# A change to a kernel

A Trainium2 kernel in raw Bass. Each change is traced through the code before it is run; then its result is given, and at the end why.

## The inputs

From the reference program:

~~~python
D_MODEL = 1024
BATCH = 1
SEQ = 256
DEPTH = 2
GRID_W = 64
CTX_LEN = 256
D_FF = 2816
FFN_RES = 0.5
N_MOD = 9
RMS_EPS = 1e-6
NA_HEADS = 8
NA_HEAD_DIM = 64
NA_WIDTH = NA_HEADS * NA_HEAD_DIM
NA_KH = 8
NA_KW = 16
SC_WIDTH = D_MODEL // 2
AB_IN = 3 * NA_WIDTH + 3 * SC_WIDTH
AB_OUT = NA_WIDTH + SC_WIDTH
HY_WIDTH = D_MODEL
HY_EMB = 33
HY_BANDS = (HY_EMB - 1) // 2
HY_FFN = 64
HY_TARGET = 1e-2
HY_FAST_PCT = 0.3
HY_SLOW_PCT = 1.5
N_EVEN = (DEPTH + 1) // 2
N_ODD = DEPTH // 2
kernel_name = 'hybrid_na_shortconv_hyena_dit'
_drawn_inputs = setup_inputs
def setup_inputs(seed: int = 0) -> dict:
    key = jax.random.key(seed)
    ks = jax.random.split(key, 26)
    f32 = jnp.float32
    nrm = lambda k, shape: jax.random.normal(k, shape, f32)
    lin = lambda k, shape, fan_in: nrm(k, shape) * fan_in ** -0.5
    return {
        'x': nrm(ks[0], (BATCH, SEQ, D_MODEL)),
        'c': nrm(ks[1], (BATCH, D_MODEL)),
        'ctx': nrm(ks[2], (BATCH, CTX_LEN, D_MODEL)),
        'c_ctx': nrm(ks[3], (D_MODEL,)),
        'w_mod': 0.5 * lin(ks[4], (DEPTH, D_MODEL, N_MOD * D_MODEL), D_MODEL),
        'b_mod': 0.02 * nrm(ks[5], (DEPTH, N_MOD * D_MODEL)),
        'norm_g': 1.0 + 0.05 * nrm(ks[6], (DEPTH, 6, D_MODEL)),
        'ffn_w_gate': lin(ks[7], (DEPTH, 2, D_MODEL, D_FF), D_MODEL),
        'ffn_w_up': lin(ks[8], (DEPTH, 2, D_MODEL, D_FF), D_MODEL),
        'ffn_w_down': lin(ks[9], (DEPTH, 2, D_FF, D_MODEL), D_FF),
        'ab_w_in': lin(ks[10], (N_EVEN, D_MODEL, AB_IN), D_MODEL),
        'na_rpb': 0.1 * nrm(ks[11], (N_EVEN, NA_HEADS, 2 * NA_KH - 1, 2 * NA_KW - 1)),
        'sc_conv_w': lin(ks[12], (N_EVEN, 3, SC_WIDTH), 3),
        'ab_w_out': lin(ks[13], (N_EVEN, AB_OUT, D_MODEL), AB_OUT),
        'hy_w_in': lin(ks[14], (N_ODD, D_MODEL, 3 * HY_WIDTH), D_MODEL),
        'hy_short_w': lin(ks[15], (N_ODD, 3, 3 * HY_WIDTH), 3),
        'hy_f_w1': lin(ks[16], (N_ODD, HY_EMB, HY_FFN), HY_EMB),
        'hy_f_b1': 0.02 * nrm(ks[17], (N_ODD, HY_FFN)),
        'hy_f_w2': lin(ks[18], (N_ODD, HY_FFN, HY_FFN), HY_FFN),
        'hy_f_b2': 0.02 * nrm(ks[19], (N_ODD, HY_FFN)),
        'hy_f_w3': lin(ks[20], (N_ODD, HY_FFN, HY_FFN), HY_FFN),
        'hy_f_b3': 0.02 * nrm(ks[21], (N_ODD, HY_FFN)),
        'hy_f_w4': lin(ks[22], (N_ODD, HY_FFN, 2 * HY_WIDTH), HY_FFN),
        'hy_sin_freq': 1.0 + 0.1 * nrm(ks[23], (N_ODD, HY_FFN)),
        'hy_bias': 0.5 * nrm(ks[24], (N_ODD, HY_WIDTH)),
        'hy_w_out': lin(ks[25], (N_ODD, HY_WIDTH, D_MODEL), HY_WIDTH),
    }
def setup_inputs(seed=0):
    import zlib
    import numpy as np
    out = dict(_drawn_inputs(seed))
    spreads = {}
    factors = {'na_rpb': 31.813,
     'hy_f_b1': 5.879,
     'hy_f_b2': 5.167,
     'hy_f_b3': 6.319,
     'ctx': 8.0,
     'c_ctx': 5.461}
    for name, (base, spread) in spreads.items():
        noise = np.random.default_rng([zlib.crc32(name.encode()), seed]).standard_normal(out[name].shape)
        drawn = base * np.exp(spread * noise) if base else spread * noise
        out[name] = __import__('jax').numpy.asarray(drawn.astype(out[name].dtype))
    for name, factor in factors.items():
        out[name] = (out[name] * factor).astype(out[name].dtype)
    return out
~~~

## The kernel

This version passes the check below. Parts that the changes do not touch are left out, as marked.

~~~python
import math
from contextlib import ExitStack
import numpy as np
import concourse.bass as bass
from concourse import mybir
F32 = mybir.dt.float32
F32R = mybir.dt.float32r
ACT = mybir.ActivationFunctionType
ALU = mybir.AluOpType
AX = mybir.AxisListType
P = 128
D = 1024
T = 256
KT = D // P
# ... lines 15 to 17 left out
HEADS = 8
DH = 64
GRID_W = 64
# ... lines 21 to 44 left out
LAT, CTX = 0, 1
AHEAD = 4
DUAL_TURNS = 6
# ... lines 48 to 53 left out
JOB_L = [AHEAD, 20, 28, 34]
# ... lines 55 to 67 left out
NORMS = [(PRE, 0, LAT, 0, 0, 1), (PRE, 0, CTX, 0, 0, 1),
# ... lines 69 to 75 left out
NTH = [sum(n[0] == NORMS[q][0] for n in NORMS[:q]) for q in range(len(NORMS))]
HI_ORDER = (2, 0, 1, 3, 6, 4, 5, 7)
# ... lines 78 to 84 left out
S_SHORT = S_CONV + 12
# ... lines 86 to 99 left out
def mod_count(layer, block, stream):
    t = COLS.index((layer, block, 1, stream))
    return t // 2 + 1 if t < BATCH_0[0] else AHEAD + sum(t >= t0 for t0 in BATCH_0[:3])
def is_gate(job):
    return job[1] in GATE_NORM
def job_row(job):
    return next(batch.index(job) for batch in BATCHES if job in batch)
def program(nc, wstream, wmod, cvec_in, bmod, gate_rows, small, x_in, ctx_in, rpb, mask_in, ident_in, turn_in, zfeat, fw1, fw2,
            fw3, fw4, fcols, window_in, dft_in, out):
# ... lines 109 to 114 stand in the diff
            return ctx.enter_context(nc.semaphore(name))
# ... lines 116 to 122 stand in the diff
        cvec = sb("cvec", [P, KT, 2])
        bm = sb("bm", [P, len(COLS) * 4])
        mod = sb("mod", [P, len(COLS) * 4])
        row_sb = sb("row_sb", [WIDE, 512])
        one_in = sb("one_in", [P, 2 * WIDE - 1])
        hot = sb("hot", [P, WIDE], F32R)
        sm = sb("sm", [P, S_COLS])
        coef = sb("coef", [P, len(NORMS), KT])
        pad = sb("pad", [P, 8])
        x_lat = sb("x_lat", [P, 2, D])
        both_hi = sb("h_hi", [P, KT, 2, T], F32R)
        both_lo = sb("h_lo", [P, KT, 2, T], F32R)
# ... lines 135 to 141 stand in the diff
        rstd = sb("rstd", [P, 2 * len(NORMS)])
        diag = sb("diag", [P, 2, P])
        gate_keep = [sb("gate_keep0", [P, D])[:, :], sb("gate_keep1", [P, D])[:, :]]
        ones_mat = sb("ones_mat", [P, P], F32R)
        gated = sb("gated", [P, 2, T])
        act = sb("act", [P, 2, T])
        act_hi = sb("act_hi", [P, 2, T], F32R)
        act_lo = sb("act_lo", [P, 2, T], F32R)
# ... lines 150 to 157 stand in the diff
            v = area[:, at[0]:at[0] + n]
            at[0] += n
            assert at[0] <= 13312
            letters = "abc"[:len(shape)]
            if len(shape) == 1:
                return v
            return v.rearrange(f"p ({' '.join(letters)}) -> p {' '.join(letters)}",
                               **{c: s for c, s in zip(letters, shape)})
        x_ctx = take(2, D)
        act_ctx = take(FT, T)
# ... lines 168 to 175 stand in the diff
        gates = take(3, T)
# ... lines 177 to 182 stand in the diff
        k_s = take(2, D)
        y_f = take(4, D)
# ... lines 185 to 190 stand in the diff
        sin_r = x0[:, 2, :]
        hid = x0[:, 3, :]
        zf = x0[:, 4, :]
        fw = x0[:, 5, :]
# ... lines 195 to 204 left out
        stats = sb("stats", [P, 4, 4])
        acc = ps("acc", [P, 4, 512])
        gu = ps("gu", [P, 2, 512])
        job_p = ps("job_p", [P, 512])
        mean_p = ps("mean_p", [P, 512])
        def region(i):
            return gu[:, i % 2, 0:T]
        def y_tile(t):
            return acc[:, 2 * t:2 * t + 2, :].rearrange("p a b -> p (a b)")
        def columns_of(q, kt):
            bank = [gu[:, 0, :], gu[:, 1, :], mean_p[:, :], gu[:, 0, :]][kt // 2] if q == 3 else acc[:, kt // 2, :]
            return bank[:, (kt % 2) * T:(kt % 2) * T + T]
        def product_b(i):
            return wm[:, 2 * i:2 * i + 2, :]
        def tap_buffer(idx):
            return conv[:, idx % 4, :] if idx < 16 else x0[:, idx - 16, :]
        def inverse_bank(c):
            return [job_p, mean_p][c % 2][:, 0:T]
# ... lines 223 to 231 stand in the diff
        gemv, colsum, mod_ready = sem("gemv_step"), sem("colsum_done"), sem("mod_ready")
        const_in, x_landed, ctx_landed, bias_in = sem("const_in"), sem("x_landed"), sem("ctx_landed"), [sem(f"bias_in{i}") for i in range(4)]
        filt_in, dft_landed = sem("filt_in"), sem("dft_landed")
        made = sem("constants_made")
        c_landed = sem("c_landed")
        alt_landed = [sem("wm_alt_landed0"), sem("wm_alt_landed1")]
        wm_used, row_out, cols_done = sem("wm_used"), sem("row_out"), sem("cols_done")
        total_split, total_done = sem("total_hi_done"), sem("total_lo_done")
        gate_in = [sem(f"gate_in{i}") for i in range(6)]
        gate_free, gate_ready = sem("gate_bank_free"), sem("gate_ready")
        y_done, y_copied, xt_copied = sem("y_done"), sem("y_copied"), sem("xt_copied")
        cs_ready = sem("cs_ready")
        ss_done, root_done, rstd_done = sem("ssum_done"), sem("root_done"), sem("rstd_done")
        coef_done, z_done, x_upd = sem("coef_done"), sem("z_done"), sem("x_updated")
        diag_done, hp_done, zt_done = sem("diag_done"), sem("columns_done"), sem("zt_done")
        hh_done, h_ready = sem("hh_done"), sem("h_ready")
        silu_done, act_mul, act_hi_done, act_lo_done = sem("silu_done"), sem("act_mul"), sem("act_hi_done"), sem("act_lo_done")
        proj_out, conv_step = sem("proj_out"), sem("conv_step")
# ... lines 250 to 256 stand in the diff
        tr_done, un_out, uf_done, yf_step = sem("tr_done"), sem("un_out"), sem("uf_done"), sem("yf_step")
        inv_done, inv_step = sem("inv_done"), sem("inv_step")
        stored = sem("stored")
        X = [x_lat, x_ctx]
        block = ctx.enter_context(nc.Block())
        @block.sync
        def _(sp):
# ... lines 264 to 270 left out
            sp.dma_start(ident[:, :], ident_in).then_inc(const_in, 16)
            sp.dma_start(turn[:, :], turn_in).then_inc(const_in, 16)
# ... lines 273 to 296 left out
        def _(pool):
            def load_job(l, used=None, count=None, dst=wm, sems=wm_landed):
                for part_ in range(4):
                    if used is not None:
                        pool.wait_ge(used, count(part_))
                    src = wmod[l] if isinstance(l, int) else wmod[bass.ds(l, 1)].rearrange("a p k n -> p (a k) n")
                    pool.dma_start(dst[:, 2 * part_:2 * part_ + 2, :],
                                   src[:, 2 * part_:2 * part_ + 2, :]).then_inc(sems[part_ // 2], 16)
            def steps_before(l):
# ... lines 306 to 312 stand in the diff
                    q0 = (r % 2) * GRID_W
                    dst = bias[q0:q0 + GRID_W, h % 4, r // 2, :].rearrange("p (y k) -> p y k", y=ROWS)
                    pool.dma_start(dst, src).then_inc(bias_in[h % 4], 16)
            def mask_bias(h):
                pool.wait_ge(bias_in[h % 4], 64 * (h // 4 + 1))
                v = bias[:, h % 4, :, :].rearrange("p t (y k) -> p (t y) k", y=ROWS)
                nc.gpsimd.tensor_tensor(v, v, mask[:, :].unsqueeze(1).to_broadcast([P, 2 * ROWS, GRID_W]),
                                        ALU.add).then_inc(masked, 1)
            def load_gate(layer, block_, streams=(LAT,)):
                g = GATE_OF[layer, block_]
                for s in streams:
                    pool.dma_start(gate_tile[layer, block_, s],
                                   bass.AP(gate_rows.tensor, gate_rows.offset + 2 * D * g, [[0, P], [1, D]])).then_inc(gate_in[g], 16)
            def load_gain(layer, block_):
                g = GATE_OF[layer, block_]
                pool.dma_start(z_tok[:, GATE_SLOT[g], :],
                               bass.AP(gate_rows.tensor, gate_rows.offset + 2 * D * g + D, [[0, P], [1, D]])).then_inc(gate_in[g], 16)
            load_job(0)
            load_job(1, dst=wm_alt, sems=alt_landed)
            load_job(2, wm_used, lambda part_: 1 + part_ // 2)
            load_job(3, wm_used, lambda part_: 3 + part_ // 2, wm_alt, alt_landed)
            load_job(AHEAD, wm_used, lambda part_: 5 + part_ // 2)
            load_gate(0, 2, (LAT, CTX))
            pool.wait_ge(h_ready, 16)
            load_gain(0, 2)
            with pool.Fori(1, DUAL_TURNS) as i:
                load_job(i + AHEAD, gemv, lambda part_: i * 16 + (2 * part_ - 6))
            pool.wait_ge(gate_ready, 4)
# ... lines 341 to 347 stand in the diff
            for h in range(4):
                load_bias(h)
            for h in range(4):
                mask_bias(h)
# ... lines 352 to 357 stand in the diff
            pool.dma_start(fw[0:HY_FFN, 64:128], fw2).then_inc(filt_in, 16)
            pool.dma_start(fw[0:HY_FFN, 128:192], fw3).then_inc(filt_in, 16)
            pool.dma_start(fc[0:HY_FFN, :], fcols).then_inc(filt_in, 16)
            pool.dma_start(dft, dft_in).then_inc(dft_landed, 16)
# ... lines 362 to 366 left out
            with pool.Fori(JOB_L[1] + 1, JOB_L[2] + 1) as l:
# ... lines 368 to 373 left out
            pool.wait_ge(inv_done, KT)
# ... lines 375 to 380 left out
        def _(a):
            def split_hi(u, phase, first=False):
                turn = u * 16 if isinstance(u, int) else None
                if isinstance(u, int):
                    a.wait_ge(landed[u % RAW], 16 * (u // RAW + 1))
                else:
                    base, i = u.base, u.i
                    a.wait_ge(landed[base % RAW], i * 32 + 16 * (base // RAW + 1))
                if not first:
                    a.wait_ge(pe_done, at_unit(u, -RING + 1))
                nc.scalar.activation(whi[:, phase % RING, :], raw[:, phase % RAW, :], ACT.Copy).then_inc(hi_done, 1)
# ... lines 392 to 401 left out
            def square(q, t):
# ... lines 403 to 407 left out
                elif kind == POST:
                    if t == 0:
                        a.wait_ge(y_done, NTH[q] + 1)
                    else:
                        a.wait_ge(pe_done, Y_END[NTH[q]])
# ... lines 413 to 415 left out
                else:
                    a.wait_ge(x_upd, 2 * NTH[q - 1] + t + 1)
# ... lines 418 to 420 left out
                nc.scalar.activation(root[:, i:i + 1], ssum[:, i:i + 1], ACT.Sqrt, bias=eps[:, 0:1],
                                     scale=1.0 / D).then_inc(root_done, 1)
            def h_his(q, kts=HI_ORDER):
                p = NTH[q]
                _, layer, stream, _, shift, _ = NORMS[q]
                for kt in kts:
                    col = mod_column(layer, shift, stream, kt)
                    if q == 0 or kt // 2 % 2 == 0:
                        a.wait_ge(zt_done, scaled(q, kt))
                        nc.scalar.activation(h_hi[stream][:, kt, :], z[:, kt, :], ACT.Copy).then_inc(hh_done, 1)
                        continue
                    a.wait_ge(coef_done, p + 1)
                    a.wait_ge(mod_ready, mod_count(layer, shift, stream))
                    if q == 1 and kt == kts[0]:
                        a.wait_ge(h_ready, KT)
                    a.wait_ge(hp_done, 4 * p + kt // 2 + 1)
                    nc.scalar.activation(z[:, kt, :], columns_of(q, kt), ACT.Identity, bias=mod[:, col:col + 1],
                                         scale=coef[:, p, kt:kt + 1])
                    nc.scalar.activation(h_hi[stream][:, kt, :], columns_of(q, kt), ACT.Identity, bias=mod[:, col:col + 1],
                                         scale=coef[:, p, kt:kt + 1]).then_inc(hh_done, 1)
# ... lines 441 to 451 left out
            def job_hi(j):
# ... lines 453 to 455 left out
                nc.scalar.activation(total_hi[:, :], part[:, :], ACT.Copy).then_inc(total_split, 1)
            def gate_silu(n, s):
                nc.scalar.activation(gated[:, s, :], gu[:, s, 0:T], ACT.Silu).then_inc(silu_done, 1)
            def act_his(n, s):
                a.wait_ge(act_mul, n + 1)
                nc.scalar.activation(act_hi[:, s, :], act[:, s, :], ACT.Copy).then_inc(act_hi_done, 1)
# ... lines 462 to 474 left out
            def context_his(ft, s, u):
# ... lines 476 to 478 left out
                nc.scalar.activation(act_hi[:, s, :], src, ACT.Copy).then_inc(act_hi_done, 1)
            def copy_y(t):
# ... lines 481 to 484 left out
                nc.scalar.activation(z_tok[:, t, :], y_tile(t), ACT.Copy).then_inc(y_copied, 1)
            def both_turn(u, n, ft, t, last=False):
                for k in range(6):
# ... lines 488 to 499 left out
                    if k in (1, 3):
                        a.wait_ge(act_mul, 2 * s + n + 1)
                        nc.scalar.activation(act_hi[:, s, :], act[:, s, :], ACT.Copy).then_inc(act_hi_done, 1)
# ... lines 503 to 516 left out
            def row(l):
# ... lines 518 to 520 left out
                nc.scalar.activation(row_sb[0:2, :], [job_p, gu[:, 0, :]][l % 2][0:2, :], ACT.Copy).then_inc(row_out, 1)
            def batch_rows(b):
                last = [job for jobs in JOBS for job in jobs].index(BATCHES[b][-1])
                a.wait_ge(colsum, last + 1)
                a.wait_ge(cols_done, AHEAD + b)
                nc.scalar.activation(row_sb[:, :], job_p[0:WIDE, :], ACT.Copy).then_inc(row_out, 1)
# ... lines 527 to 552 left out
            beside = {0: lambda: square(2, 0), 1: lambda: (square(2, 1), batch_rows(0)), 5: lambda: square(3, 0),
                      6: lambda: square(3, 1), 9: lambda: h_his(3, (0, 1)), 10: lambda: h_his(3, (2, 3)),
                      11: lambda: h_his(3, (4, 5)), 13: lambda: h_his(3, (6, 7))}
            for ft in range(FT):
                if ft + 2 < FT:
                    context_his(ft + 2, ft % 2, Unit(U_CD + ft + 2))
                split(Unit(U_CD + ft + RING))
                if ft in beside:
                    beside[ft]()
# ... lines 562 to 578 stand in the diff
                if idx in beside:
                    beside[idx]()
            def exps(h):
                for t in range(2):
# ... lines 583 to 586 left out
                    nc.scalar.activation(prob[:, i % 4, :], scores(i), ACT.Exp, bias=stats[:, i % 4, 1:2],
                                         accum_out=stats[:, i % 4, 2:3]).then_inc(p_exp, 1)
# ... lines 589 to 596 left out
            for t in range(4):
                nc.scalar.activation(v_n[:, t, :], acc[:, t, :], ACT.Copy).then_inc(proj_out, 1)
            for h in range(HEADS):
                for t in range(2):
                    i = 2 * h + t
                    a.wait_ge(pt_done, i + 1)
                    if h >= 2:
                        a.wait_ge(pv_done, h - 1)
                    nc.scalar.activation(prob_t[h % 2][:, :, t * P:(t + 1) * P],
                                         acc[:, t, :].rearrange("p (k q) -> p k q", k=4),
# ... lines 607 to 612 stand in the diff
                        nc.scalar.activation(m_hi[:, 4 + c, :], conv_b[:, c, :], ACT.Copy).then_inc(m_half, 1)
            for c in range(6):
                split(Unit(U_ABO + c + RING))
            load_table(ACT.Sqrt)
# ... lines 617 to 646 left out
            def mixed_hi(c):
                a.wait_ge(inv_step, 2 * c + 2)
                nc.scalar.activation(m_hi[:, c, :], conv[:, c % 4, :], ACT.Copy).then_inc(m_half, 1)
            for idx in range(24):
# ... lines 651 to 654 left out
                nc.scalar.activation(tap_buffer(idx), region(idx), ACT.Copy,
                                     scale=sm[:, S_SHORT + 24 + j:S_SHORT + 25 + j]).then_inc(hy_act, 1)
# ... lines 657 to 659 left out
                if idx in (TR_AT[0] + 1, TR_AT[1] + 1):
                    g = (TR_AT[0] + 1, TR_AT[1] + 1).index(idx)
                    a.wait_ge(tr_done, g + 1)
                    nc.scalar.activation(u_n[:, 0, g * 512:g * 512 + 512], job_p[:, :], ACT.Copy).then_inc(un_out, 1)
                    nc.scalar.activation(u_n[:, 1, g * 512:g * 512 + 512], mean_p[:, :], ACT.Copy).then_inc(un_out, 1)
# ... lines 665 to 678 left out
        def _(v):
            def split(u):
# ... lines 681 to 683 left out
                nc.vector.tensor_tensor(wlo[:, u.base % RING, :], raw[:, u.base % RAW, :],
                                        whi[:, u.base % RING, :].bitcast(F32), ALU.subtract).then_inc(lo_done, 1)
# ... lines 686 to 701 left out
            def job_lo(j, row_):
# ... lines 703 to 706 left out
                nc.vector.tensor_tensor(total_lo[:, :], part[:, :], total_hi[:, :].bitcast(F32),
                                        ALU.subtract).then_inc(total_done, 1)
            def gate_out(j, job):
# ... lines 710 to 714 left out
                nc.vector.tensor_tensor(tile, mean_p[:, :], tile, ALU.add).then_inc(gate_free, 1)
                v.wait_ge(gate_free, n + 1)
                nc.vector.scalar_tensor_tensor(out=tile, in0=tile, scalar=GATE_RES[block_],
                                               in1=z_tok[:, GATE_SLOT[g], half * 512:half * 512 + 512],
                                               op0=ALU.mult, op1=ALU.mult).then_inc(gate_ready, 1)
# ... lines 720 to 747 left out
            def scale(q, t, cols=slice(0, D)):
# ... lines 749 to 778 left out
            def h_los(q, kts=None):
                if kts is not None:
                    for kt in kts:
                        if kt // 2 % 2 == 0:
                            scale_columns(q, kt)
                    for kt in kts:
                        h_lo_of(q, kt)
                    return
                scale_columns(q, 0)
                scale_columns(q, 1)
                h_lo_of(q, 0)
                h_lo_of(q, 1)
                h_lo_of(q, 2)
                scale_columns(q, 4)
                h_lo_of(q, 3)
                scale_columns(q, 5)
                for kt in range(4, KT):
                    h_lo_of(q, kt)
# ... lines 797 to 868 left out
            def context_los(ft, s):
                v.wait_ge(act_hi_done, ft + (FT + 1))
                src = act_ctx[:, ft, :] if isinstance(ft, int) else act_ctx[:, bass.ds(ft, 1), :].rearrange("p a b -> p (a b)")
                nc.vector.tensor_tensor(act_lo[:, s, :], src, act_hi[:, s, :].bitcast(F32),
                                        ALU.subtract).then_inc(act_lo_done, 1)
            def both_turn(u, n, ft, i, dual):
# ... lines 875 to 891 left out
                for k in range(6):
# ... lines 893 to 896 left out
                    if k in (1, 3):
                        v.wait_ge(silu_done, ft + (s + 1))
                        v.wait_ge(pe_done, at_unit(u, k + 1))
                        nc.vector.tensor_tensor(act[:, s, :], gated[:, 0, :], gu[:, 1, 0:T], ALU.mult).then_inc(act_mul, 1)
                        dst = act_ctx[:, ft + s, :] if isinstance(ft, int) \
                            else act_ctx[:, bass.ds(ft + s, 1), :].rearrange("p a b -> p (a b)")
                        nc.vector.tensor_tensor(dst, gated[:, 1, :], gu[:, 1, T:2 * T], ALU.mult).then_inc(act_mul, 1)
# ... lines 904 to 927 left out
            for b in range(4):
                v.wait_ge(hp_done, b + 1)
                nc.vector.tensor_copy(z[:, 2 * b:2 * b + 2, :].rearrange("p a b -> p (a b)"), acc[:, b, :]).then_inc(xt_copied, 1)
# ... lines 931 to 935 left out
            norm_coef(0)
            norm_coef(1)
            first_los()
            split(Unit(RAW))
# ... lines 940 to 945 stand in the diff
                if end is None:
                    both_turn(Unit(6 * i), 4 * i, 2 * i, i, i < DUAL_TURNS)
                else:
                    with v.Fori(i, end) as j:
                        both_turn(Unit(0, j), j * 4, j * 2, j, i < DUAL_TURNS)
            def token_post(q, t):
                reciprocal(q, t)
                scale(q, t)
# ... lines 954 to 963 left out
            def short_conv(c):
                n = 5 * c
                v.wait_ge(proj_out, 4 + 3 * c + 3)
                nc.vector.tensor_tensor(prod[:, 0, :], gates[:, 0, :], gates[:, 1, :], ALU.mult).then_inc(conv_step, 1)
                v.wait_ge(conv_step, n + 1)
                w = [sm[:, S_CONV + 4 * i + c:S_CONV + 4 * i + c + 1] for i in range(3)]
                nc.vector.tensor_scalar(conv_b[:, c, :], prod[:, 0, :], w[1], None, ALU.mult).then_inc(conv_step, 1)
                v.wait_ge(conv_step, n + 2)
                nc.vector.scalar_tensor_tensor(out=conv_b[:, c, 1:T], in0=prod[:, 0, 0:T - 1], scalar=w[0],
                                               in1=conv_b[:, c, 1:T], op0=ALU.mult, op1=ALU.add).then_inc(conv_step, 1)
                v.wait_ge(conv_step, n + 3)
                nc.vector.scalar_tensor_tensor(out=conv_b[:, c, 0:T - 1], in0=prod[:, 0, 1:T], scalar=w[2],
                                               in1=conv_b[:, c, 0:T - 1], op0=ALU.mult, op1=ALU.add).then_inc(conv_step, 1)
                v.wait_ge(conv_step, n + 4)
                nc.vector.tensor_tensor(conv_b[:, c, :], conv_b[:, c, :], gates[:, 2, :], ALU.mult).then_inc(conv_step, 1)
            def maxima(h):
                for t in range(2):
                    i, n = 2 * h + t, soft_of(2 * h + t)
                    v.wait_ge(s_done, i + 1)
                    if i >= 4:
                        v.wait_ge(p_norm, i - 3)
                    nc.vector.tensor_reduce(stats[:, i % 4, 0:1], scores(i), AX.X, ALU.max).then_inc(soft_step, 1)
                    v.wait_ge(soft_step, n + 1)
                    nc.vector.tensor_scalar(stats[:, i % 4, 1:2], stats[:, i % 4, 0:1], -1.0, None, ALU.mult).then_inc(s_max, 1)
# ... lines 988 to 995 stand in the diff
            def pair_out(pair):
                v.wait_ge(pv_done, 2 * pair + 2)
                o = pair_bank(pair)[:, 0:T]
                nc.vector.tensor_copy(m_hi[:, pair, :], o).then_inc(m_half, 1)
                v.wait_ge(m_half, 4 + pair + 1)
                nc.vector.tensor_tensor(m_lo[:, pair, :], o, m_hi[:, pair, :].bitcast(F32),
                                        ALU.subtract).then_inc(m_ready, 1)
            def normalise(h):
                for t in range(2):
                    i = 2 * h + t
# ... lines 1006 to 1017 stand in the diff
                if idx in beside:
# ... lines 1019 to 1031 stand in the diff
                        nc.vector.tensor_tensor(m_lo[:, 4 + c, :], conv_b[:, c, :], m_hi[:, 4 + c, :].bitcast(F32),
                                                ALU.subtract).then_inc(m_ready, 1)
                if h % 2 == 0 and h >= 4:
                    pair_out(h // 2 - 2)
            pair_out(HEADS // 2 - 2)
            pair_out(HEADS // 2 - 1)
# ... lines 1038 to 1089 left out
            def taps(idx):
# ... lines 1091 to 1096 left out
                nc.vector.scalar_tensor_tensor(out=c[:, 1:T], in0=r[:, 0:T - 1], scalar=w0, in1=c[:, 1:T],
                                               op0=ALU.mult, op1=ALU.add).then_inc(hy_step, 1)
                v.wait_ge(hy_step, n + 1)
                nc.vector.scalar_tensor_tensor(out=c[:, 0:T - 1], in0=r[:, 1:T], scalar=w2, in1=c[:, 0:T - 1],
                                               op0=ALU.mult, op1=ALU.add).then_inc(hy_step, 1)
                v.wait_ge(hy_step, n + 2)
                if idx < 16 and idx % 2:
                    nc.vector.tensor_tensor(u_t[:, idx // 2, :], conv[:, (idx - 1) % 4, :], c, ALU.mult).then_inc(hy_step, 1)
            def inverse_out(c):
# ... lines 1106 to 1109 left out
                nc.vector.scalar_tensor_tensor(out=conv[:, c % 4, :], in0=u_t[:, c, :], scalar=b, in1=inverse_bank(c),
                                               op0=ALU.mult, op1=ALU.add).then_inc(inv_step, 1)
                v.wait_ge(inv_step, 2 * c + 1)
                nc.vector.tensor_tensor(conv[:, c % 4, :], conv[:, c % 4, :], x0[:, c, :], ALU.mult).then_inc(inv_step, 1)
                v.wait_ge(m_half, 8 + c + 1)
                nc.vector.tensor_tensor(m_lo[:, c, :], conv[:, c % 4, :], m_hi[:, c, :].bitcast(F32),
                                        ALU.subtract).then_inc(m_ready, 1)
            def spectrum_product(g, step_):
# ... lines 1118 to 1121 left out
                if step_ == 4:
                    v.wait_ge(yf_step, YF_STEPS * g + 4)
                    nc.vector.tensor_tensor(product_b(1)[0:1, 0, :], acc[0:1, 2, :], k_nyq[g][0:1, :], ALU.mult).then_inc(yf_step, 1)
                    return
                if step_ in (5, 6):
                    v.wait_ge(yf_step, YF_STEPS * g + (5 if step_ == 6 else 3))
                    dst = (re, s_)[step_ - 5]
                    nc.vector.tensor_tensor(dst, dst, product_b(step_ - 5), (ALU.subtract, ALU.add)[step_ - 5]).then_inc(yf_step, 1)
# ... lines 1130 to 1132 left out
                nc.vector.tensor_tensor(dst, acc[:, banks, :], k_[:, :, cols], ALU.mult).then_inc(yf_step, 1)
# ... lines 1134 to 1158 left out
        def _(pe):
# ... lines 1160 to 1175 left out
            def job_sum(j, job=None, first=False):
# ... lines 1177 to 1184 left out
                nc.tensor.matmul(job_p[0:WIDE, :], hot[:, :], total_hi[:, :], start=first, stop=False,
                                 skip_group_check=True)
                nc.tensor.matmul(job_p[0:WIDE, :], hot[:, :], total_lo[:, :], start=False, stop=True,
                                 skip_group_check=True).then_inc(colsum, 1)
# ... lines 1189 to 1205 left out
            def token_product(t, kt_first, kt_last, x_hi, x_lo, s):
                tok = slice(t * P, t * P + P)
# ... lines 1208 to 1274 left out
            def ahead(l):
                src, sems = ((wm, wm_landed), (wm_alt, alt_landed))[l % 2]
# ... lines 1277 to 1350 left out
            pe.wait_ge(mod_ready, AHEAD)
# ... lines 1352 to 1374 left out
            def keep_warm(n):
                for _ in range(n):
                    nc.tensor.matmul(gu[:, 1, 0:P], ident[:, :], ident[:, :], start=True, stop=True)
            lat = (h_hi[LAT], h_lo[LAT])
            pe.wait_ge(h_ready, 8 * 3)
            pe.wait_ge(act_mul, 2 * FT)
# ... lines 1381 to 1386 stand in the diff
                    norm_columns(5, 1)
            con = (h_hi[CTX], h_lo[CTX])
# ... lines 1389 to 1410 stand in the diff
                pe.wait_ge(lo_done, u.base + 1)
                for half in range(2):
                    kt = 2 * c + half
                    w_hi, w_lo = (w[:, s, half * 512:half * 512 + 512] for w in (whi, wlo))
                    for t in range(4):
                        st = t // 2
                        tok = slice((t % 2) * P, (t % 2) * P + P)
                        x_hi, x_lo = h_hi[st][:, kt, tok], h_lo[st][:, kt, tok]
                        nc.tensor.matmul(acc[:, t, :], x_hi, w_hi, start=(kt == 0), stop=False, skip_group_check=True)
                        nc.tensor.matmul(acc[:, t, :], x_lo, w_hi, start=False, stop=False, skip_group_check=True)
# ... lines 1421 to 1426 stand in the diff
                    pe.wait_ge(proj_out, 24)
                pe.wait_ge(pt_out, 2 * h + 2)
                pair = h // 2
# ... lines 1430 to 1436 stand in the diff
                                           prob_t[h % 2][:, k, :], start=(k == 0), stop=(k == 3))
                ins.then_inc(pv_done, 1)
            for h in range(HEADS):
                for t in range(2):
                    i = 2 * h + t
                    pe.wait_ge(p_norm, i + 1)
# ... lines 1443 to 1452 stand in the diff
            def projected(u, kt, first, last, ready, spectra=None):
                pe.wait_ge(lo_done, u.base + 1)
                pe.wait_ge(m_ready, ready)
                for t in range(2):
                    if spectra is not None:
                        pe.wait_ge(yf_step, spectra[t])
                    ins = token_product(t, first, last, m_hi[:, kt, :], m_lo[:, kt, :], u.base % RING)
# ... lines 1460 to 1473 left out
            def filter_layer(l):
# ... lines 1475 to 1481 left out
                nc.tensor.matmul(mean_p[H, 0:T], w, x_, start=True, stop=True).then_inc(fp, 1)
            def filter_out(i):
                th, half = i % 2, i // 2
                if i == 0:
                    pe.wait_ge(fa, 3)
                    pe.wait_ge(mod_ready, AHEAD + 3)
# ... lines 1488 to 1493 left out
            def spectrum(i):
# ... lines 1495 to 1498 left out
                for th in range(2):
                    if what == "nyquist":
                        out_, w_, x_ = spectrum_bank(i)[0:1, :], dft[:, 2 + th, 0:1], p_f
                    else:
                        base = 0 if what == "re" else 2
# ... lines 1504 to 1525 left out
            def u_spectrum(g, b):
# ... lines 1527 to 1530 left out
                base = 0 if b < 2 else 2
# ... lines 1532 to 1568 left out
    def __init__(self, base, i=None):
        self.base, self.i = base, i
# ... lines 1571 to 1607 left out
def rows(w):
# ... lines 1609 to 1640 left out
def constants():
# ... lines 1642 to 1663 left out
    turn = np.kron(np.eye(2, dtype=f), np.eye(GRID_W, dtype=f)[::-1])
# ... lines 1665 to 1684 left out
~~~

## The check

Each version is built for the chip and then run in the instruction-level simulator with its race detector on. The run must end, and the outputs must be finite and agree with the reference within bounds. A version can fail by a data race, a semaphore race, a deadlock, NaN or inf, wrong values, a read of memory that it has not written, or a refusal by the build. The simulator fills memory that was never written with NaN and refuses most reads of bytes that still belong to an earlier tile.

## Change 1, to the kernel above

~~~diff
--- before.py
+++ after.py
@@ -109,6 +109,10 @@
     with ExitStack() as ctx:
         def sb(name, shape, dt=F32):
             return ctx.enter_context(nc.sbuf_tensor(name, shape, dt))
+        def both(name, shape):
+            with nc.sbuf_tensor(name, shape, F32) as plain:
+                pass
+            return plain, sb(name + "_r", shape, F32R)
         def ps(name, shape):
             return ctx.enter_context(nc.psum_tensor(name, shape, F32))
         def sem(name):
@@ -116,7 +120,7 @@
         raw = sb("raw", [P, RAW, UNIT])
         whi = sb("whi", [P, RING, UNIT], F32R)
         wlo = sb("wlo", [P, RING, UNIT], F32R)
-        wm = sb("wm", [P, 8, 512])
+        wm, wm_r = both("wm", [P, 8, 512])
         part = sb("part", [P, 512])
         total_hi = sb("total_hi", [P, 512], F32R)
         total_lo = sb("total_lo", [P, 512], F32R)
@@ -135,7 +139,7 @@
         h_hi = [both_hi[:, :, s, :] for s in (LAT, CTX)]
         h_lo = [both_lo[:, :, s, :] for s in (LAT, CTX)]
         m_hi, m_lo = h_hi[CTX], h_lo[CTX]
-        z = sb("z", [P, KT, T])
+        z, z_r = both("z", [P, KT, T])
         z_tok = z[:, :, :].rearrange("p (t a) b -> p t (a b)", t=2)
         ssum = sb("ssum", [P, 2 * len(NORMS)])
         root = sb("root", [P, 2 * len(NORMS)])
@@ -150,8 +154,9 @@
         eps = sb("eps", [P, 1])
         ident = sb("ident", [P, P])
         turn = sb("turn", [P, P])
+        turn_r = sb("turn_r", [P, P], F32R)
         mask = sb("mask", [P, GRID_W])
-        area = sb("area", [P, 13312])
+        area, area_r = both("area", [P, 13312])
         at = [0]
         def take(*shape):
             n = int(np.prod(shape))
@@ -168,8 +173,9 @@
         wm_alt = act_ctx[:, 0:16, :].rearrange("p a b -> p (a b)").rearrange("p (k n) -> p k n", n=512)
         at[0] = KT * T
         bias = take(4, 2, T)
-        q_t = take(4, T)
-        k_t = take(4, 2 * T)
+        q_at = at[0]
+        take(4, T)
+        take(4, 2 * T)
         v_n = take(4, 512)
         conv_b = take(4, T)
         prob = take(4, 2 * T)
@@ -177,6 +183,7 @@
         prod = take(1, T)
         at[0] -= 4 * T
         prob_t = [take(4, T), x_ctx[:, 0, :].rearrange("p (a b) -> p a b", a=4)]
+        prob_diag = act[:, :, :].rearrange("p s (i q) -> p (s i) q", q=P)
         gate_2 = [prob[:, 0:2, :].rearrange("p a b -> p (a b)"), prob[:, 2:4, :].rearrange("p a b -> p (a b)")]
         at[0] = 0
         k_re = take(2, D)
@@ -185,6 +192,10 @@
         dft = take(8, T)
         x0 = take(KT, T)
         conv = take(4, T)
+        q_both = area_r[:, q_at:q_at + 2 * D].rearrange("p (h q) -> p h q", h=HEADS)
+        k_both = wm_r
+        k_lo = z_r[:, :, :].rearrange("p (j a) b -> p j (a b)", a=2)
+        bias_slots = [area_r[:, o:o + D].rearrange("p (s t k) -> p s t k", s=2, t=2) for o in (q_at + 2 * D, D)]
         k_nyq = [part, row_sb]
         sin_a = x0[:, 0, :]
         sin_k = x0[:, 1, :]
@@ -223,9 +234,21 @@
         def spectrum_bank(i):
             return [gu[:, 0, :], gu[:, 1, :], job_p[:, :]][i] if i < 3 else [mean_p[:, :], job_p[:, :]][(i - 3) % 2]
         def scores(i):
-            return [gu[:, 0, :], gu[:, 1, :], job_p[:, :], mean_p[:, :]][i % 4]
+            return [job_p[:, :], mean_p[:, :], gu[:, 0, :], gu[:, 1, :]][i % 4]
         def pair_bank(pair):
-            return acc[:, 2 + pair % 2, :] if pair < 3 else gu[:, 0, :]
+            return acc[:, 2 + pair % 2, :] if pair < 3 else job_p[:, :]
+        def head_rows(h):
+            return slice(DH * (h % 2), DH * (h % 2) + DH)
+        def other_rows(h):
+            return head_rows(h + 1)
+        def bias_part(h, part_):
+            if h < 2:
+                return bias_slots[h][:, part_, :, :]
+            if h == 2:
+                return (act_hi, act_lo)[part_][:, :, :]
+            if h == 3:
+                return (total_hi, total_lo)[part_][:, :].rearrange("p (t k) -> p t k", t=2)
+            return (both_hi, both_lo)[part_][:, 2 * h - 8:2 * h - 6, LAT, :]
         landed = [sem(f"unit_landed{i}") for i in range(RAW)]
         hi_done, lo_done, pe_done = sem("hi_done"), sem("lo_done"), sem("pe_done")
         wm_landed = [sem("wm_landed0"), sem("wm_landed1")]
@@ -250,7 +273,8 @@
         s_done, s_max, p_exp, p_norm = sem("s_done"), sem("s_max"), sem("p_exp"), sem("p_norm")
         soft_step = sem("soft_step")
         pt_done, pt_out, pv_done = sem("pt_done"), sem("pt_out"), sem("pv_done")
-        masked = sem("masked")
+        masked, bias_hi, bias_ready, turn_made = sem("masked"), sem("bias_hi"), sem("bias_ready"), sem("turn_made")
+        qk_lo, k_copied = sem("qk_lo"), sem("k_copied")
         m_half, m_ready = sem("m_hi_done"), sem("m_ready")
         hy_act, hy_step, u_ready = sem("hy_act"), sem("hy_step"), sem("u_ready")
         fp, fa, fd = sem("filter_pe"), sem("filter_act"), sem("filter_dve")
@@ -306,7 +330,7 @@
                 return lambda part_: l * 8 + (10 + 2 * part_)
             def load_bias(h):
                 if h >= 4:
-                    pool.wait_ge(p_exp, 2 * (h - 4) + 2)
+                    pool.wait_ge(bias_ready, h - 3)
                 for r in range(ROWS):
                     src = bass.AP(rpb.tensor, rpb.offset + (h * 15 + 7 - r) * 127,
                                   [[1, GRID_W], [127, ROWS], [1, GRID_W]])
@@ -341,7 +365,7 @@
             for b in (5, 8):
                 load_gate(0, b)
                 load_gain(0, b)
-            with pool.Fori(AHEAD + DUAL_TURNS, JOB_L[1] + 1) as l:
+            with pool.Fori(AHEAD + DUAL_TURNS, JOB_L[1]) as l:
                 load_job(l, gemv, steps_before(l))
             pool.wait_ge(const_in, 16 * 5)
             pool.wait_ge(pe_done, U_AB)
@@ -352,6 +376,8 @@
             for h in range(4, HEADS):
                 load_bias(h)
                 mask_bias(h)
+            pool.wait_ge(s_done, 2 * HEADS)
+            load_job(JOB_L[1])
             pool.wait_ge(x_upd, 2 * 3)
             pool.dma_start(zf[0:HY_EMB, :], zfeat).then_inc(filt_in, 16)
             pool.dma_start(fw[0:HY_EMB, 0:64], fw1).then_inc(filt_in, 16)
@@ -562,17 +588,30 @@
             def take_out(idx):
                 a.wait_ge(pe_done, U_AB + idx + 1)
                 if idx < 4:
-                    ins = nc.scalar.activation(q_t[:, idx, :], region(idx), ACT.Copy, scale=DH ** -0.5)
+                    for h in (2 * idx, 2 * idx + 1):
+                        ins = nc.scalar.activation(q_both[head_rows(h), h, :], region(idx)[head_rows(h), :], ACT.Copy,
+                                                   scale=DH ** -0.5)
                 elif idx < 16:
                     if idx >= 7:
                         a.wait_ge(conv_step, 5 * ((idx - 4) // 3))
                     ins = nc.scalar.activation(gates[:, (idx - 4) % 3, :], region(idx), ACT.Copy)
                 else:
-                    ins = nc.scalar.activation(k_t[:, idx - 16, :], gu[:, idx % 2, :], ACT.Copy)
+                    for h in (2 * idx - 32, 2 * idx - 31):
+                        ins = nc.scalar.activation(k_both[head_rows(h), h, :], gu[head_rows(h), idx % 2, :], ACT.Copy)
                 ins.then_inc(proj_out, 1)
+                if idx >= 16:
+                    a.wait_ge(proj_out, idx + 1)
+                    for h in (2 * idx - 32, 2 * idx - 31):
+                        nc.scalar.activation(k_both[other_rows(h), h, :], k_both[head_rows(h), h, :].bitcast(F32),
+                                             ACT.Copy).then_inc(k_copied, 1)
+            def bias_his(h):
+                if h == 1:
+                    a.wait_ge(hp_done, 4 * NTH[5] + 4)
+                a.wait_ge(masked, h + 1)
+                nc.scalar.activation(bias_part(h, 0), bias[:, h % 4, :, :], ACT.Copy).then_inc(bias_hi, 1)
             beside = {0: lambda: square(4, 0), 1: lambda: square(4, 1), 4: lambda: square(5, 0), 5: lambda: square(5, 1),
                       8: lambda: h_his(5, (0, 1)), 9: lambda: h_his(5, (2, 3)), 10: lambda: h_his(5, (4, 5)),
-                      11: lambda: h_his(5, (6, 7))}
+                      11: lambda: h_his(5, (6, 7)), **{12 + h: lambda h=h: bias_his(h) for h in range(4)}}
             for idx in range(20):
                 take_out(idx)
                 split(Unit(U_AB + idx + RING))
@@ -607,6 +646,8 @@
                                          ACT.Copy).then_inc(pt_out, 1)
                 if h + 2 < HEADS:
                     exps(h + 2)
+                if h < 4:
+                    bias_his(4 + h)
                 if h == 0:
                     for c in range(4):
                         a.wait_ge(conv_step, 5 * (c + 1))
@@ -940,6 +981,7 @@
             h_los(1)
             for u in range(RAW + 1, RING):
                 split(Unit(u))
+            nc.vector.tensor_copy(turn_r[:, :], turn[:, :]).then_inc(turn_made, 1)
             v.wait_ge(made, 4)
             v.wait_ge(cs_ready, 1)
             for i, end in turns_of(0):
@@ -988,8 +1030,7 @@
             def soft_of(i):
                 return soft_base[i]
             soft_base, recip_base, n = {}, {}, 0
-            for base, h in [(soft_base, 0), (soft_base, 1), (recip_base, 0), (recip_base, 1)] \
-                    + [(base, h) for h in range(2, HEADS) for base in (soft_base, recip_base)]:
+            for base, h in [(soft_base, 0), (soft_base, 1)]                     + [x for h in range(HEADS) for x in ((recip_base, h), (soft_base, h + 2)) if x[1] < HEADS]:
                 for t in range(2):
                     base[2 * h + t] = n
                     n += 1
@@ -1006,12 +1047,32 @@
                     v.wait_ge(p_exp, i + 1)
                     nc.vector.reciprocal(stats[:, i % 4, 3:4], stats[:, i % 4, 2:3]).then_inc(soft_step, 1)
                     v.wait_ge(soft_step, recip_base[i] + 1)
-                    nc.vector.tensor_scalar(prob[:, i % 4, :], prob[:, i % 4, :], stats[:, i % 4, 3:4], None,
+                    nc.vector.tensor_scalar(prob_diag[:, i % 4, :], ident[:, :], stats[:, i % 4, 3:4], None,
                                             ALU.mult).then_inc(p_norm, 1)
+            def q_los(j):
+                v.wait_ge(proj_out, j + 1)
+                for h in (2 * j, 2 * j + 1):
+                    nc.vector.scalar_tensor_tensor(out=q_both[other_rows(h), h, :], in0=region(j)[head_rows(h), :],
+                                                   scalar=DH ** -0.5, in1=q_both[head_rows(h), h, :].bitcast(F32),
+                                                   op0=ALU.mult, op1=ALU.subtract).then_inc(qk_lo, 1)
+            def k_los(j):
+                v.wait_ge(proj_out, 16 + j + 1)
+                for h in (2 * j, 2 * j + 1):
+                    nc.vector.tensor_tensor(k_lo[head_rows(h), j, :], gu[head_rows(h), j % 2, :],
+                                            k_both[head_rows(h), h, :].bitcast(F32), ALU.subtract).then_inc(qk_lo, 1)
+            def bias_los(h):
+                v.wait_ge(bias_hi, h + 1)
+                nc.vector.tensor_tensor(bias_part(h, 1), bias[:, h % 4, :, :], bias_part(h, 0).bitcast(F32),
+                                        ALU.subtract).then_inc(bias_ready, 1)
             beside = {1: lambda: token_post(4, 0), 2: lambda: (add(4, 0), token_post(4, 1)), 3: lambda: add(4, 1),
                       5: lambda: spread(5, 0), 6: lambda: spread(5, 1), 8: lambda: h_los(5, (0, 1)),
-                      9: lambda: h_los(5, (2, 3)), 10: lambda: h_los(5, (4, 5)), 11: lambda: h_los(5, (6, 7))}
+                      9: lambda: h_los(5, (2, 3)), 10: lambda: h_los(5, (4, 5)), 11: lambda: h_los(5, (6, 7)),
+                      **{13 + h: lambda h=h: bias_los(h) for h in range(4)}}
             for idx in range(24):
+                if idx < 4:
+                    q_los(idx)
+                if 16 <= idx < 20:
+                    k_los(idx - 16)
                 if idx >= 6 and idx % 3 == 0 and idx <= 15:
                     short_conv(idx // 3 - 2)
                 split(Unit(U_AB + idx + RING))
@@ -1019,13 +1080,19 @@
                     beside[idx]()
                 if idx == 20:
                     maxima(0)
+                if idx == 21:
                     maxima(1)
-                if idx == 21:
                     normalise(0)
+                if idx == 23:
+                    maxima(2)
                     normalise(1)
+                    maxima(3)
             for h in range(2, HEADS):
-                maxima(h)
                 normalise(h)
+                if h + 2 < HEADS:
+                    maxima(h + 2)
+                if h < 6:
+                    bias_los(h + 2)
                 if h == 2:
                     for c in range(4):
                         v.wait_ge(m_half, c + 1)
@@ -1381,6 +1448,8 @@
             for idx in range(16):
                 if idx >= 2:
                     pe.wait_ge(proj_out, idx - 1)
+                if 2 <= idx < 6:
+                    pe.wait_ge(qk_lo, 2 * (idx - 1))
                 column_unit(Unit(U_AB + idx), region(idx), lat)
                 if idx == 7:
                     norm_columns(5, 0)
@@ -1389,22 +1458,30 @@
             pe.wait_ge(h_ready, 8 * 4)
             for idx in range(16, 20):
                 pe.wait_ge(proj_out, idx - 1)
+                if idx >= 18:
+                    pe.wait_ge(qk_lo, 8 + 2 * (idx - 17))
                 column_unit(Unit(U_AB + idx), gu[:, idx % 2, :], (both_hi, both_lo))
             def score(h):
-                rows = slice(DH * (h % 2), DH * (h % 2) + DH)
-                pe.wait_ge(masked, h + 1)
+                rows = head_rows(h)
+                pe.wait_ge(bias_ready, h + 1)
+                if h < 2:
+                    pe.wait_ge(k_copied, (2, 8)[h])
+                    pe.wait_ge(qk_lo, (10, 16)[h])
                 for t in range(2):
                     i = 2 * h + t
                     if h >= 2:
                         pe.wait_ge(p_exp, i - 3)
-                    nc.tensor.matmul(scores(i), q_t[rows, h // 2, t * P:(t + 1) * P], k_t[rows, h // 2, :],
-                                     start=True, stop=False, skip_group_check=True)
-                    nc.tensor.matmul(scores(i)[:, 0:T], turn[:, :], bias[:, h % 4, t, :], start=False, stop=True,
+                    tok = slice(t * P, t * P + P)
+                    nc.tensor.matmul(scores(i), q_both[:, h, tok], k_both[:, h, :], start=True, stop=False, skip_group_check=True)
+                    nc.tensor.matmul(scores(i), q_both[rows, h, tok], k_lo[rows, h // 2, :], start=False, stop=False,
+                                     skip_group_check=True)
+                    nc.tensor.matmul(scores(i)[:, 0:T], turn_r[:, :], bias_part(h, 0)[:, t, :], start=False, stop=False,
+                                     skip_group_check=True)
+                    nc.tensor.matmul(scores(i)[:, 0:T], turn_r[:, :], bias_part(h, 1)[:, t, :], start=False, stop=True,
                                      skip_group_check=True).then_inc(s_done, 1)
-            pe.wait_ge(proj_out, 20)
+            pe.wait_ge(turn_made, 1)
             pe.wait_ge(mod_ready, AHEAD + 1)
             score(0)
-            score(1)
             for c in range(4):
                 u = Unit(U_AB + 20 + c)
                 s = u.base % RING
@@ -1421,6 +1498,9 @@
                         ins = nc.tensor.matmul(acc[:, t, :], x_hi, w_lo, start=False, stop=(kt == KT - 1),
                                                skip_group_check=True)
                 ins.then_inc(pe_done, 1)
+                if c == 0:
+                    score(1)
+            score(2)
             pe.wait_ge(proj_out, 22)
             def values(h):
                 if h == 0:
@@ -1430,7 +1510,7 @@
                 if h == 4:
                     pe.wait_ge(m_ready, 4 + 1)
                 if h == 6:
-                    pe.wait_ge(p_exp, 14)
+                    pe.wait_ge(p_exp, 13)
                 rows = slice(DH * (h % 2), DH * (h % 2) + DH)
                 for k in range(4):
                     ins = nc.tensor.matmul(pair_bank(pair)[rows, 0:T], v_n[:, k, h * DH:(h + 1) * DH],
@@ -1443,10 +1523,11 @@
                     if h:
                         pe.wait_ge(pt_out, i - 1)
                     for k in range(4):
-                        ins = nc.tensor.transpose(acc[:, t, k * P:(k + 1) * P], prob[:, i % 4, k * P:(k + 1) * P], ident[:, :])
+                        ins = nc.tensor.matmul(acc[:, t, k * P:(k + 1) * P], prob[:, i % 4, k * P:(k + 1) * P],
+                                               prob_diag[:, i % 4, :], start=True, stop=True)
                     ins.then_inc(pt_done, 1)
-                if h + 2 < HEADS:
-                    score(h + 2)
+                if h + 3 < HEADS:
+                    score(h + 3)
                 if h:
                     values(h - 1)
             values(HEADS - 1)
~~~

### Trace

1. Hunks in order.
 - `both()` allocates an F32 tensor, frees it, and allocates an F32R twin: `wm/wm_r`, `z/z_r`, `area/area_r`. `turn_r` is new.
 - `q_t`/`k_t` give way to `q_both` (area), `k_both` (wm), `k_lo` (z) and `bias_slots`; `prob_diag` lies in `act`.
 - `scores(i)` rotates job_p, mean_p, gu0, gu1; pair 3 moves to job_p; `bias_part` is new.
 - Semaphores `bias_hi`, `bias_ready`, `turn_made`, `qk_lo`, `k_copied` are new.
 - Pool: `load_bias` waits on `bias_ready`; job 20 loads after `s_done` 16.
 - ACT: split q/k copies, `bias_his`.
 - DVE: `turn_r` copy, `soft_base` order, diagonal in `normalise`, `q_los`, `k_los`, `bias_los`, reordered softmax loop.
 - PE: `qk_lo` waits, four-matmul `score`, new score placement, `p_exp` 13, matmul against the diagonal instead of transpose, `score(h + 3)`.

2. Area offsets. `at[0] = KT * T` is 2048; `bias` takes 2048..4096, so `q_at` = 4096. `q_both` is 4096..6144, slot 0 is 6144..7168, and `v_n` starts at 7168. Slot 1 is 1024..2048, the second half of `x_ctx`. `prob_t[1]` is 0..1024, so it does not meet slot 1. `bias_his(1)` waits `hp_done, 4 * NTH[5] + 4`, the last column product of the context norm, so slot 1 is dead when written.

3. Are F32R operands legal and written? `k_both` head rows are written by ACT from gu and the other rows by ACT from `k_both`, all with F32R outputs. `q_both` other rows are written by DVE from PSUM plus one SBUF input, so only one tensor input is PSUM. Partition starts are 0 and 64. `turn_r` is written by DVE before `turn_made`, which PE awaits. `prob` and `prob_diag` are both F32. Each name has a writer.

4. Arithmetic of `score`. Over 128 rows, head rows give q_hi·k_hi and other rows give q_lo·k_hi; the second matmul adds q_hi·k_lo. The bias halves follow through `turn_r`. The first matmul has start=True over all 512 columns, so the Trainium skill's PSUM page has it clear the bank's bits and the rest accumulate. Values hold. The diagonal matmul gives prob.T with column q scaled by 1/sum(q), the normalised transpose.

5. Can PE overwrite gu before DVE reads it? At idx 2 PE waits `qk_lo` 2, at idx 5 it waits 8; at idx 18 it waits 10, at idx 19 it waits 12. `q_los(0)` gives 2, `q_los(3)` gives 8, `k_los(0)` gives 10. Each bank is released by its last reader. `score(1)`, in gu0/gu1, waits `qk_lo` 16 and `k_copied` 8, after all gu reads.

6. wm and z as keys. Job 20 is loaded only after `s_done` 16, when every matmul on `k_both` is done; in the printed order `batch_rows(0)` waits `colsum` before ACT reaches the k copies. The exact job list is left out, but it is not needed for the finding. z is last used by `h_los(5)` at idx 11, before `k_los` at 16. These places are quiet.

7. Step counts. `soft_base` order is s0, s1, r0, s2, r1, s3, r2, s4, and so on. DVE issues maxima(0), maxima(1), normalise(0), maxima(2), normalise(1), maxima(3), normalise(2), maxima(4). They agree. `prob_diag` slot 0 is rewritten by normalise(2), which waits `p_exp` 5; ACT issues exps(2) after `pt_done` 2, so the old diagonal has been read.

8. Do the first scores complete? `bias_los(0..3)` sit at DVE idx 13..16, so `bias_ready` reaches 4. score(0), score(1), score(2) wait 1, 2, 3. score(3), issued by PE at h = 0, waits 4. All can be met from that side, and `s_done` reaches 8. The lines placing ACT's exps(0) and exps(1) are left out; whether they sit before a split that the moved maxima(1) needs cannot be told.

9. Does score(4) complete? PE at h = 1 runs `score(h + 3)`, that is score(4), and meets `pe.wait_ge(bias_ready, h + 1)`, a wait for 5. The fifth increment can come only from `bias_los(4)`, since `bias_ready` is incremented nowhere else in the printed lines and the semaphore is new with this diff. The DVE loop at h = 2 is, in order:
 - `normalise(h)`, i.e. normalise(2);
 - `maxima(h + 2)`, i.e. maxima(4);
 - `bias_los(h + 2)`, i.e. bias_los(4).

10. Does maxima(4) pass without score(4)? Its first trip has i = 8 and waits `v.wait_ge(s_done, i + 1)`, that is 9. `s_done` gets one increment per (h, t): heads 0..3 give 8. The ninth belongs to score(4), t = 0, which stands behind the `bias_ready` 5 wait. So DVE waits on PE for `s_done` 9, and PE waits on DVE for `bias_ready` 5. Both waits sit in in-order streams, and bias_los(4) is behind maxima(4).

11. Could another engine break the cycle? ACT's `bias_his(4)` runs at h = 0 and supplies `bias_hi` 5, and Pool loads bias 4 once `bias_ready` is 1; neither increments `bias_ready` or `s_done`. No schedule avoids the wait. Pool then also stays behind `s_done` 16, so job 20 never loads.

12. Weighing. Layout, banks, key halves and softmax counts close. The cycle between maxima(4) and score(4) is certain, needs no left-out line, and comes before any output of the attention. Nothing found earlier raises a race or a build refusal. The forecast is a hang in the attention loop, with DVE waiting for `s_done` 9 and PE waiting for `bias_ready` 5.

Verdict before the run: it deadlocks (chance of passing: 3 in 100).

### Result

The version deadlocked.

~~~text
DeadlockException: Deadlock detected!
simulate(): machine quiescent with 5 timeline(s) still parked — deadlock:
  Core 0: DVE waits for PE, PE waits for DVE.
  The program has branches, so an instruction said to be still to come may never run.
  Core 0: DVE is stuck at I-3741 (EventSemaphore, just before kernel.py:1027): s_done (Sem158) is 8 and must be >= 9. PE I-7813 (Matmult, kernel.py:1480) would add 1, but comes 4 instructions after I-7809, where PE is stuck; 7 more instructions would add to it.
  Core 0: PE is stuck at I-7809 (EventSemaphore, just before kernel.py:1475): bias_ready (Sem168) is 4 and must be >= 5. DVE I-3751 (TensorTensor, kernel.py:1065) would add 1, but comes 6 instructions after I-3741, where DVE is stuck; 3 more instructions would add to it.
  Core 0: SP is stuck at I-11988 (FusedRegOps, just before kernel.py:289): lo_done (Sem104) is 118 and must be >= 119. DVE I-3853 (TensorTensor, kernel.py:725) would add 1, but comes 60 instructions after I-3741, where DVE is stuck; 159 more instructions would add to it.
  Core 0: PL is stuck at I-323 (DMACopy, kernel.py:327): s_done (Sem158) is 8 and must be >= 16. PE I-7813 (Matmult, kernel.py:1480) would add 1, but comes 4 instructions after I-7809, where PE is stuck; 7 more instructions would add to it.
  Core 0: ACT is stuck at I-1306 (EventSemaphore, just before kernel.py:644): pt_done (Sem163) is 4 and must be >= 5. PE I-7830 (Matmult, kernel.py:1526) would add 1, but comes 18 instructions after I-7809, where PE is stuck; 11 more instructions would add to it.
~~~

## Trying a fix

Steps 9 and 10 found it: DVE is stuck on `s_done` 8, needing 9, inside `maxima(4)`; PE is stuck on `bias_ready` 4, needing 5, inside `score(4)`. A repair must issue each `bias_los(h + 2)` before `maxima(h + 2)`; heads 5 to 7 share the slip.

~~~diff
--- before.py
+++ after.py
@@ -1090,8 +1090,8 @@
             for h in range(2, HEADS):
                 normalise(h)
+                if h < 6:
+                    bias_los(h + 2)
                 if h + 2 < HEADS:
                     maxima(h + 2)
-                if h < 6:
-                    bias_los(h + 2)
                 if h == 2:
                     for c in range(4):
~~~

`bias_los(4)` needs only `bias_hi` 5, which ACT gives at h = 0 after `exps(2)`, so `score(4)` can run before `maxima(4)`; heads 5 to 7 follow the same order. `soft_base` is unaffected, because `bias_los` does not increment `soft_step`. The new risk is a fault hidden behind the hang, such as the late load of job 20 or the move of pair 3 to `job_p`. A pass is likely. Chance of passing: 83 in 100.

The patched version passed the check.

The run confirms that the swap ends the hang and that no second fault lay behind it in the simulator; the patched version was not run on a chip. The patch cures the fault: one reordering of DVE's loop serves heads 4 to 7, and the change stays whole. `maxima(h + 2)` now also stands behind the `bias_hi` wait, which adds no new dependence, since its score needs those bias halves first. The check asked for no other edit.

## Why change 1 failed

An engine's stream is in order, so an instruction that supplies a consumer must not stand behind a wait for that consumer's result. The rule comes from the code and the message. Before the change, `score` waited on `masked`, which Pool increments, so DVE did not supply it. The waits are real semaphore waits, and the Trainium skill's page "Debugging Trainium Hangs" names unsatisfiable waits as a cause; no chip run was made.

The trace in hindsight. The forecast was right. Steps 9 and 10 decided it, and step 11 rightly kept Pool behind its wait for all the scores.

Step 6 rested partly on left-out lines for the earlier readers of `wm` and `z`, and step 8 left open where exps(0) and exps(1) stand. The failing run got as far as ACT's third head, so the first heads' softmax does complete. The patched version differs only in the place of `bias_los`, so the simulator raised no objection to the layout, bank and count checks of steps 2 to 7 either; that says nothing about the chip.

To carry over. When a change makes an engine produce a new input for another engine's instruction whose result it awaits, directly or through further engines, list both in issue order for every trip, here every head past the prefilled ones: the producer must stand before the wait on the result. Here DVE reaches both for the same head in one trip, `maxima(h + 2)` and `bias_los(h + 2)`, so their order alone decides.
